# A change to a kernel

A Trainium2 kernel in raw Bass. Each change is traced through the code before it is run; then its result is given, and at the end why.

## The inputs

From the reference program:

~~~python
D_MODEL = 1024
BATCH = 1
SEQ = 1024
DEPTH = 1
D_CONV = 512
CONV_K = 3
N_HEADS = 8
HEAD_DIM = 64
D_ATTN = N_HEADS * HEAD_DIM
N_IDX_HEADS = 8
IDX_DIM = 64
TOPK_MAX = 256
Q_BLOCK = 128
N_BUCKETS = 32
MAX_EXACT = 16
MAX_DISTANCE = 128
D_FF = -(-8 * D_MODEL // (3 * 256)) * 256
EPS = 1e-6
PROJ_SIZES = (
    D_CONV, D_CONV, D_CONV,
    D_ATTN, HEAD_DIM, HEAD_DIM,
    N_IDX_HEADS * IDX_DIM, IDX_DIM,
    N_IDX_HEADS,
    D_MODEL, D_MODEL,
)
N_PROJ = int(sum(PROJ_SIZES))
PROJ_SPLITS = [int(v) for v in np.cumsum(PROJ_SIZES)[:-1]]
DEPTH_2 = 2
N_A = DEPTH_2 // 2
N_B = DEPTH_2 - N_A
EXPAND = 2
A_WIDTH = EXPAND * D_MODEL
POOL_WINDOWS = (2, 4, 8, 16)
N_POOL_GROUPS = len(POOL_WINDOWS)
GROUP_WIDTH = A_WIDTH // N_POOL_GROUPS
N_HEADS_2 = D_MODEL // HEAD_DIM
N_KV_HEADS = max(1, N_HEADS_2 // 8)
GQA_GROUPS = N_HEADS_2 // N_KV_HEADS
B_WIDTH = N_HEADS_2 * HEAD_DIM
WINDOW = 128
BLOCK = 128
NEG_INF = -1e30
_drawn_inputs = setup_inputs
def setup_inputs(seed=0):
    out = dict(first_inputs(seed))
    for name, value in second_inputs(seed + 1).items():
        if name != "x":
            out[name + "_2"] = value
    return out
def setup_inputs(seed=0):
    import zlib
    import numpy as np
    out = dict(_drawn_inputs(seed))
    spreads = {}
    factors = {'b_gate': 8.0,
     'g_ffn': 4.18,
     'g_final': 2.687,
     'norm_g_2': 4.14,
     'ada_b_2': 3.817,
     'a_scale_2': 3.036,
     'kv_norm_g_2': 8.0,
     'kv_ada_b_2': 8.0,
     'b_sinks_2': 37.023,
     'rel_bias_2': 3.197}
    for name, (base, spread) in spreads.items():
        noise = np.random.default_rng([zlib.crc32(name.encode()), seed]).standard_normal(out[name].shape)
        drawn = base * np.exp(spread * noise) if base else spread * noise
        out[name] = __import__('jax').numpy.asarray(drawn.astype(out[name].dtype))
    for name, factor in factors.items():
        out[name] = (out[name] * factor).astype(out[name].dtype)
    return out
~~~

## The kernel

This version passes the check below. Parts that the changes do not touch are left out, as marked.

~~~python
from contextlib import ExitStack
import numpy as np
import concourse.bass as bass
from concourse import mybir
F32 = mybir.dt.float32
FR = mybir.dt.float32r
ALU = mybir.AluOpType
ACT = mybir.ActivationFunctionType
AXX = mybir.AxisListType.X
S = 1024
NT = 8
T = 4096
# ... lines 13 to 28 left out
    def up(self, *events):
        self.n += self.step
        for event in events:
            self.table[event] = (self.name, self.n)
        return self.sem
class Ins:
    def then_inc(self, sem, n):
        return self
# ... lines 37 to 39 left out
    def wait_ge(self, signal, n):
        if signal is not None and self.passed.get(signal.name, 0) < n:
            self.e.wait_ge(signal.sem, n)
            self.passed[signal.name] = n
# ... lines 44 to 47 left out
    def activation(self, *a, **k):
        return self.e.activation(*a, **k) if self.e else Ins()
    def tensor_tensor(self, *a, **k):
        return self.e.tensor_tensor(*a, **k) if self.e else Ins()
# ... lines 52 to 71 left out
    def dma_start(self, *a, **k):
        return self.e.dma_start(*a, **k) if self.e else Ins()
# ... lines 74 to 80 left out
        self.ap, self.before, self.taken = ap, [], 0
# ... lines 82 to 91 left out
class Net:
# ... lines 93 to 96 left out
        self.by = "pool"
        self.sig = {}
        self.units = self.n_blocks = 0
    def tell(self, name, sem, step=1):
        self.sig[name] = Signal(self.table, name, sem, step)
        return self.sig[name]
    def at(self, *event):
        if self.dry:
            return None, 0
        name, n = self.table[event]
        return self.sig[name], n
    def sb(self, name, tile, cols=S, dt=F32, off=0, parts=128):
        key = (name, tile, dt)
        if key not in self.mem:
            self.mem[key] = self.nc.alloc_sbuf_tensor_at(name, [parts, cols], dt, offset=BASE + tile * T + off)
        return self.mem[key]
# ... lines 113 to 118 left out
    def setup(self):
# ... lines 120 to 127 left out
            self.mem["ps"] = [self.nc.alloc_psum_tensor(f"ps{i}", [128, S], F32) for i in range(4)]
# ... lines 129 to 144 left out
        self.st = small("st", 128)
# ... lines 146 to 153 left out
        self.gb = self.sb("gbias", 51, 384, off=2048, parts=32)
# ... lines 155 to 167 left out
        smt = m("sm", 28, cols=off[-1])
        self.SM = [smt[:, off[b]:off[b + 1]] for b in range(NT)]
        self.T1 = m("t1", 34, cols=2048)
# ... lines 171 to 174 left out
        self.OT = m("ot", 8, cols=4096)
# ... lines 176 to 187 left out
        self.bh2 = [m(f"bh2{j}", i, FR) for j, i in enumerate((4, 5, 6, 7, 0, 1, 16, 17))]
        self.bl2 = [m(f"bl2{j}", i, FR) for j, i in enumerate((32, 33, 34, 35, 2, 3, 18, 19))]
# ... lines 190 to 204 left out
        self.kx0, self.kx1, self.vt = m("kx0", 28), m("kx1", 29), m("vt", 30)
        self.K2 = [(m(f"k2h{i}", 8 + 2 * i, FR), m(f"k2l{i}", 9 + 2 * i, FR)) for i in range(2)]
        self.V2 = m("v2f", 12)
        self.nsk = self.sb("nsk", 51, 16, F32, 2816)
        self.T2 = [m(f"t2{i}", 24 + 2 * i, cols=2048) for i in range(2)]
        self.PT2 = [m(f"ptw{i}", t) for i, t in enumerate((13, 14, 15, 31))]
        self.qb = [(m(f"q2h{i}", 20 + i, FR), m(f"q2l{i}", 22 + i, FR)) for i in range(2)]
# ... lines 212 to 219 stand in the diff
        self.gd = self.dram("gdist", [24, 384])
        self.cv = self.dram("cv", [512, S])
        self.gates = self.dram("gates", [2048, S])
        self.xs = self.dram("xs", [S, S])
        self.hd = self.dram("hd", [22 * 128, S])
        self.qd = self.dram("qd", [3072, S])
# ... lines 226 to 231 left out
        self.spare = [m(f"spare{i}", t) for i, t in enumerate((34, 35, 14, 15))]
        self.n2 = Norm("n2", self.XO, t[0], None, None, half(t[3])[:1], None, direct=True)
        self.quot = self.sb("quot", 51, 512)
        self.g1sq = self.sb("g1sq", 51, 256, off=2048)
# ... lines 236 to 241 left out
        self.n5 = five("n5", self.Y)
    def seven(self, name, tiles):
        def parts(i, off, dt, n):
            return self.sb(f"{name}{n}{i}", MAIN + i, 512, dt, off)[:, :]
# ... lines 246 to 271 left out
    def ps(self, key):
        return self.places[key]
# ... lines 274 to 294 left out
    def add_raw(self, name, tile, after=()):
        self.raws.append([(name, self.sb(f"raw{name}", tile)), tuple(after)])
    def add_slot(self, tile, after=()):
# ... lines 298 to 346 left out
        at = {kind: b0 + i for i, kind in enumerate(kinds)}
# ... lines 348 to 381 left out
    def act_w(self, e, key, ahead=6):
        while self.n_act < self.upto(key, ahead):
            b = self.n_act
            kind, u, c, n, pair = self.blocks[b]
            for event in self.slot_free[b]:
                e.wait_ge(*self.at(*event))
            e.wait_ge(*(self.at("raw", u) if kind == "w" else self.at("wsum", b)))
            src = self.raw_of[u][1][:, c:c + n] if kind == "w" else self.block_sum(b)
            e.activation(self.block_hi(b)[:, 0:n], src, ACT.Copy).then_inc(self.sig["whi"].up(("bhi", b)), 1)
            self.n_act += 1
    def block_sums(self, e, b, signal):
        kind, u, c, n, pair = self.blocks[b]
        u, v, at = pair
# ... lines 395 to 417 left out
    def low_w(self, e, who, key, ahead, signal):
        end, at = self.upto(key, ahead), self.made_by[who]
        while at[0] < end:
# ... lines 421 to 435 left out
            e.tensor_tensor(self.block_lo(b)[:, 0:n], src, self.block_hi(b)[:, 0:n].bitcast(F32),
                            ALU.subtract).then_inc(signal.up(("blo", b)), 1)
    def pool_w(self, e, key, ahead=6):
        self.low_w(e, "pool", key, ahead, self.sig["wlo"])
# ... lines 440 to 442 left out
        for _ in self.gemm_steps(e, *a, **k):
            pass
    def gemm_steps(self, e, key, u, acts, halves=(0, 1), col0=0, m=128, hooks={}, end=True, wide=True):
        _, nk, n = self.plan[u]
# ... lines 447 to 475 left out
        for before in half.before:
            e.wait_ge(*self.at("free", before))
        self.takes += 1
        half.before, half.taken = [key], self.takes
# ... lines 480 to 537 left out
        u, at = self.pair(key, w0, w1)
# ... lines 539 to 555 left out
    def act_p1(self, e, key, to, free):
# ... lines 557 to 559 left out
        e.activation(to, self.ps((key, "a")), ACT.Copy).then_inc(self.sig["evac"].up(("p1", key)), 1)
    def dve_uv(self, e, key, o):
# ... lines 562 to 564 left out
        e.tensor_tensor(U, U, self.ps((key, "b")), ALU.subtract).then_inc(vec.up(("U", key), ("free", (key, "b"))), 1)
# ... lines 566 to 573 left out
    def dve_c12(self, e, key, o, to, free=()):
# ... lines 575 to 682 left out
    def act_rstd(self, e, nm, h):
        c = slice(h * 512, h * 512 + 512)
        p = self.ps(("sums", nm.name, h))
        for k in range(2 if nm.two else 1):
            e.wait_ge(*self.at("prod", "rstd", nm.name, h, k))
            marks = [("r", nm.name, h, k)] + ([("free", ("sums", nm.name, h))] if k or not nm.two else [])
            e.activation((nm.R, nm.acc2)[k][:, c], p[:, k * 512:k * 512 + 512], ACT.Copy).then_inc(
# ... lines 690 to 698 left out
    def dve_steps(self, e, nm, p, h, g, lo, hi, shift=None, after=(), turned=False, tiles=None):
# ... lines 700 to 702 left out
        for j in range(NT + 1):
# ... lines 704 to 719 left out
            if k >= 0 and k % 2 == 0:
# ... lines 721 to 727 left out
                if shift is None:
                    e.tensor_tensor(lo[k][:, c], s, hi[k][:, c].bitcast(F32), ALU.subtract).then_inc(
                        self.sig["vlo"].up(*marks), 1)
                else:
                    e.scalar_tensor_tensor(out=lo[k][:, c], in0=s, scalar=shift(k), in1=hi[k][:, c].bitcast(F32),
                                           op0=ALU.add, op1=ALU.subtract).then_inc(self.sig["vlo"].up(*marks), 1)
# ... lines 734 to 738 left out
    def act_steps(self, e, nm, p, h, hi, shift=None, after=(), tiles=None):
        c = slice(h * 512, h * 512 + 512)
        for j in range(NT):
# ... lines 742 to 752 left out
            else:
                e.activation(hi[j][:, c], s, ACT.Copy).then_inc(done(("nhi", nm.name, p, h, j)), 1)
            yield j
    def pool_scaled(self, e, nm, p, h, lo, hi, hooks={}, tiles=range(NT)):
        c = slice(h * 512, h * 512 + 512)
        for j in tiles[1::2]:
            i = self.sc_place(nm, p, j)
            e.wait_ge(*self.at("nhi", nm.name, p, h, j))
            e.tensor_tensor(lo[j][:, c], nm.sc[i % len(nm.sc)], hi[j][:, c].bitcast(F32), ALU.subtract).then_inc(
# ... lines 762 to 767 left out
        for before in first if i < 4 else [("prod", "sq", nm.name, (i - 4) // 8, (i - 4) % 8)]:
# ... lines 769 to 789 left out
    def pe_sums2(self, e, nm, h):
        e.wait_ge(*self.at("rows", nm.name, h))
# ... lines 792 to 828 left out
    def dve_scale(self, e, nm, j, h, g, before=()):
# ... lines 830 to 841 left out
    def block_low(self, e, B, block, i, src, shift=None):
# ... lines 843 to 845 left out
        if shift is None:
            e.tensor_tensor(B.lo[block][i], src, hi, ALU.subtract).then_inc(done, 1)
        else:
            e.scalar_tensor_tensor(out=B.lo[block][i], in0=src, scalar=shift, in1=hi, op0=ALU.add,
                                   op1=ALU.subtract).then_inc(done, 1)
    def act_high(self, e, B, block, i, src, shift=None):
        done = self.sig["ahi"].up(("sethi", B.name, block, i))
        if shift is None:
            e.activation(B.hi[block][i], src, ACT.Copy).then_inc(done, 1)
# ... lines 855 to 868 left out
    def dve_set1(self, e, nm, B, g, after, hooks={}, shift=None):
# ... lines 870 to 875 left out
        for block in ("T1", "T3", "T2", "B22", "T4"):
# ... lines 877 to 880 left out
            for i in range(5):
                if i < 4 and block == "T1":
                    e.wait_ge(*self.at("scaled", nm.name, 1, i))
                    e.tensor_tensor(src[i], x0[i], x1[i], ALU.subtract).then_inc(vec.up(("set", B.name, "T1", i)), 1)
                if i < 4 and block == "T3":
# ... lines 886 to 888 left out
                    if shift is None:
                        e.tensor_tensor(src[i], x1[4 + i], x1[i], ALU.subtract).then_inc(done, 1)
                    else:
                        e.scalar_tensor_tensor(out=src[i], in0=x1[4 + i], scalar=self.dsh[:, i:i + 1], in1=x1[i],
                                               op0=ALU.add, op1=ALU.subtract).then_inc(done, 1)
# ... lines 894 to 901 left out
                if i and block == "T2":
                    e.wait_ge(*self.at("set", B.name, "T2", i - 1))
                    done = vec.up(("set", B.name, "T4", i - 1))
                    if shift is None:
                        e.tensor_tensor(B.f32["T4"][i - 1], src[i - 1], x0[3 + i], ALU.subtract).then_inc(done, 1)
                    else:
                        e.scalar_tensor_tensor(out=B.f32["T4"][i - 1], in0=src[i - 1], scalar=shift(3 + i),
                                               in1=x0[3 + i], op0=ALU.subtract, op1=ALU.subtract).then_inc(done, 1)
# ... lines 910 to 914 left out
    def act_set1(self, e, nm, B, after, hooks={}, shift=None):
# ... lines 916 to 926 left out
    def dve_t1(self, e, i):
# ... lines 928 to 930 left out
        e.tensor_tensor(self.B2.f32["T1"][i], x[:, 0:512], x[:, 512:1024], ALU.subtract).then_inc(
            self.sig["vec"].up(("set", "B2", "T1", i)), 1)
    def dve_t3(self, e, i):
# ... lines 934 to 936 left out
        e.tensor_tensor(x[:, 512:1024], y[:, 512:1024], x[:, 512:1024], ALU.subtract).then_inc(
# ... lines 938 to 944 left out
    def dve_t4(self, e, i):
        e.wait_ge(*self.at("set", "B2", "T2", i))
        e.tensor_tensor(self.B2.f32["T4"][i], self.B2.f32["T2"][i], self.XO[4 + i][:, 0:512], ALU.subtract).then_inc(
# ... lines 948 to 971 left out
    def sp_start(self, e):
        A, C, sig = self.A, self.C, self.sig
        e.dma_start(self.ident[:, :], C["ident"]).then_inc(sig["id"].up(("id",)), 16)
# ... lines 975 to 986 left out
    def act_rows(self, e):
        for name, r in ROWS:
# ... lines 989 to 994 left out
            if n1:
                e.dma_start(self.va[r:r + n1, 0:128], src[0:n1, :]).then_inc(self.sig["rows"].up(("rows",)), 16)
# ... lines 997 to 1008 left out
    def pe_start(self, e):
        h = self.halves
        e.wait_ge(*self.at("id"))
# ... lines 1012 to 1015 left out
        e.wait_ge(*self.at("rows"))
# ... lines 1017 to 1031 left out
    def act_turned(self, e, h, j):
        e.wait_ge(*self.at("prod", "xt", h, j))
        e.activation(self.XT[j][:, h * 512:h * 512 + 512], self.ps(("xt", h, j)), ACT.Copy).then_inc(
# ... lines 1035 to 1148 left out
    def sp_index(self, e):
# ... lines 1150 to 1159 left out
        e.dma_start(self.kt2[0:64, :], self.kt[0:64, :]).then_inc(self.sig["swap0"].up(("first", 0)), 16)
        e.dma_start(self.kt2[64:128, :], self.kt[0:64, :]).then_inc(self.sig["swap0"].up(("swap", 0)), 16)
        self.sp_w(e, ("iq", 1))
        e.wait_ge(*self.at("table"))
        e.dma_start(self.gd, self.gb[0:24, :]).then_inc(self.sig["gst"].up(("gst",)), 16)
# ... lines 1165 to 1168 left out
    def act_k_hi(self, e, i, after):
# ... lines 1170 to 1172 left out
        e.activation(self.KH[:, :], self.kt2[:, :], ACT.Copy).then_inc(self.sig["ahi"].up(("khi", i)), 1)
    def k_lo(self, e, i, signal):
        e.wait_ge(*self.at("khi", i))
        e.tensor_tensor(self.KL[:, :], self.kt2[:, :], self.KH[:, :].bitcast(F32), ALU.subtract).then_inc(
            signal.up(("klo", i)), 1)
    def act_index(self, e):
# ... lines 1179 to 1183 left out
        e.activation(self.kt[0:72, :], self.ps("ik")[0:72, :], ACT.Copy).then_inc(
            self.sig["evac"].up(("kt0",), ("free", "ik")), 1)
        for j in range(4):
# ... lines 1187 to 1190 left out
            e.activation(self.qh[j][:, :], self.ps(("iq", j))[:, :], ACT.Copy).then_inc(
# ... lines 1192 to 1210 left out
    def dve_q_lo(self, e, j):
        e.wait_ge(*self.at("iqh", j))
        e.wait_ge(*self.at("xd", 4 + j))
        e.scalar_tensor_tensor(out=self.ql[j][:, :], in0=self.ps(("iq", j))[:, :], scalar=1.0,
                               in1=self.qh[j][:, :].bitcast(F32), op0=ALU.mult, op1=ALU.subtract).then_inc(
# ... lines 1216 to 1228 left out
        ps = [self.take(e, key, W > 512) for key in keys]
# ... lines 1230 to 1364 left out
    def sp_qkv(self, e):
# ... lines 1366 to 1368 left out
        e.dma_start(self.kt2[0:64, :], self.kt[0:64, :]).then_inc(self.sig["swap1"].up(("first", 1)), 16)
        e.dma_start(self.kt2[64:128, :], self.kt[0:64, :]).then_inc(self.sig["swap1"].up(("swap", 1)), 16)
        for j in range(4):
            self.sp_w(e, ("q", j))
            if j == 1:
                e.wait_ge(*self.at("gst"))
# ... lines 1375 to 1377 left out
    def act_qkv(self, e):
# ... lines 1379 to 1382 left out
        e.activation(self.kt[:, :], self.ps("kv"), ACT.Copy).then_inc(self.sig["evac"].up(("kt1",), ("free", "kv")), 1)
# ... lines 1384 to 1397 left out
    def pool_qkv(self, e):
        self.pool_w(e, "kv")
        self.k_lo(e, 1, self.sig["plo"])
        for j in range(4):
            self.pool_w(e, ("q", j), 4 if j == 3 else 6)
            if j < 3:
                i = self.QT + j
                e.wait_ge(*self.at("qhi", j))
                e.tensor_tensor(self.ql[j][:, :], self.tmp[i % 5][:, :], self.qh[j][:, :].bitcast(F32),
                                ALU.subtract).then_inc(self.sig["plo"].up(("qlo", j), ("tfree", i)), 1)
# ... lines 1408 to 1418 left out
    def act_values(self, e, key, row, after):
# ... lines 1420 to 1422 left out
        e.activation(self.VF[:, :].rearrange("p (i c) -> p i c", c=64),
                     self.ps(key)[:, :].rearrange("p (i c) -> p i c", c=128)[:, :, row:row + 64], ACT.Copy).then_inc(
            self.sig["evac"].up(("values",), ("free", key)), 1)
    def pe_attend(self, e):
        self.pe_values_pads(e, "v1", self.kt, ("kt1",))
        def score(n, late=True):
# ... lines 1429 to 1434 left out
            for part, (s0, s1) in enumerate(self.parts1(b)):
# ... lines 1436 to 1439 left out
                ins.then_inc(self.sig["prod"].up(*(("prod", ("s", n + k, part)) for k in (0, 1))), 1)
# ... lines 1441 to 1495 left out
    def turned1(self, e, n, by, signal):
        b, hd = self.ITEMS1[n]
        for part, i0, i1 in self.turns1(b):
# ... lines 1499 to 1501 left out
            e.wait_ge(*self.at("prod", ("p", n, part)))
            to, src = self.PT[n % 8][:, i0 * 128:i1 * 128], self.ps(("p", n, part))[:, 0:(i1 - i0) * 128]
            ins = e.activation(to, src, ACT.Copy) if by == "act" else e.tensor_copy(to, src)
            ins.then_inc(signal.up(("pt", n, part), ("free", ("p", n, part))), 1)
    def last_of(self, i):
        return max(n for n in range(64) if n % 7 == (59 + i) % 5)
    def act_attend(self, e):
        def shares(n):
            b, hd = self.ITEMS1[n]
            if hd == 7:
# ... lines 1512 to 1514 left out
                e.activation(self.RS[:, :], self.ps(("r", b)), ACT.Copy).then_inc(
# ... lines 1516 to 1518 left out
        def stored(n):
            b, hd = self.ITEMS1[n]
            if n % 2:
                o = self.OT[:, hd // 2 * S + b * 128:hd // 2 * S + b * 128 + 128]
                e.wait_ge(*self.at("pv", n // 2))
                e.activation(o, self.ps(("o", n // 2))[:, 0:128], ACT.Copy).then_inc(
# ... lines 1525 to 1533 left out
        def conv(n):
# ... lines 1535 to 1537 left out
            for j in range(4):
                e.wait_ge(*self.at("chl", j))
                e.activation(self.ch[j][:, :], self.tmp[(self.CH + j) % 5][:, :], ACT.Copy).then_inc(
# ... lines 1541 to 1550 left out
        e.activation(self.qh[3][:, :], self.ps(("q", 3))[:, :], ACT.Copy).then_inc(self.sig["ahi"].up(("qhi", 3)), 1)
# ... lines 1552 to 1556 left out
    def dve_attend(self, e):
# ... lines 1558 to 1605 left out
        e.scalar_tensor_tensor(out=self.ql[3][:, :], in0=self.ps(("q", 3))[:, :], scalar=1.0,
                               in1=self.qh[3][:, :].bitcast(F32), op0=ALU.mult, op1=ALU.subtract).then_inc(
            self.sig["vlo"].up(("qlo", 3), ("free", ("q", 3))), 1)
        pipeline(64, [(0, top_far), (2, share), (0, top_near), (3, self.odd(turned)), (2, self.even(turned))])
    def pool_attend(self, e):
        t1 = self.T1[:, :].rearrange("p (h c) -> p h c", h=8)[:, :, 0:128]
        e.wait_ge(*self.at("t1", 7))
# ... lines 1613 to 1683 left out
    def act_branch(self, e):
        for event in self.ATTENDED:
            e.wait_ge(*self.at(*event))
        for j in range(4):
            e.activation(self.oh[j][:, :], self.OT[:, j * S:j * S + S], ACT.Copy).then_inc(
                self.sig["ahi"].up(("ohi", j)), 1)
        for j0 in range(0, 8, 2):
            for side in (0, 1):
                self.act_w(e, ("branch", side, j0))
                if side:
                    for j in (j0, j0 + 1):
                        e.wait_ge(*self.at("merged", j))
                        e.activation(self.mh[j][:, :], self.merged(j), ACT.Copy).then_inc(
# ... lines 1697 to 1699 left out
    def conv_lo(self, e, j, signal):
        e.wait_ge(*self.at("chi", j))
        e.tensor_tensor(self.cl[j][:, :], self.tmp[(self.CH + j) % 5][:, :], self.ch[j][:, :].bitcast(F32),
                        ALU.subtract).then_inc(signal.up(("clo", j), ("tfree", self.CH + j)), 1)
    def dve_branch(self, e):
# ... lines 1705 to 1708 left out
        for j in range(4):
            e.wait_ge(*self.at("ohi", j))
            e.tensor_tensor(self.ol[j][:, :], self.OT[:, j * S:j * S + S], self.oh[j][:, :].bitcast(F32),
                            ALU.subtract).then_inc(self.sig["vlo"].up(("olo", j)), 1)
# ... lines 1713 to 1722 left out
    def pool_branch(self, e):
# ... lines 1724 to 1727 left out
        for j0 in range(0, 8, 2):
            for side in (0, 1):
                self.pool_w(e, ("branch", side, j0))
                if side:
                    for j in (j0, j0 + 1):
                        i = self.BR + 4 * (j // 2) + j % 2
                        e.wait_ge(*self.at("mhi", j))
                        e.tensor_tensor(self.ml[j][:, :], self.merged(j), self.mh[j][:, :].bitcast(F32),
                                        ALU.subtract).then_inc(self.sig["plo"].up(("mlo", j), ("tfree", i)), 1)
# ... lines 1737 to 1759 left out
    def dve_update(self, e, nm, name, h, j, before, gate=None, squares=True):
# ... lines 1761 to 1806 left out
    def dve_out(self, e):
# ... lines 1808 to 1810 left out
        def t1():
# ... lines 1812 to 1841 left out
    def pe_down(self, e, name, g, W, rows, tiles, places, hooks={}):
# ... lines 1843 to 1864 left out
        self.by = "dve"
# ... lines 1866 to 1872 left out
        self.by = "pool"
    def ada_part(self, f):
        return (f - 4) // 2, (f - 4) % 2
    def pe_ada(self, e, f):
        if not 4 <= f <= 19:
            return
        g, part = self.ada_part(f)
# ... lines 1880 to 1884 left out
        ins.then_inc(self.sig["prod"].up(("prod", ("ada", g, part)), ("prod", ("ada", g))), 1)
    def act_ada(self, e, f):
        if not 4 <= f <= 19:
            return
        g, part = self.ada_part(f)
        e.wait_ge(*self.at("prod", ("ada", g, part)))
        for i in range(4):
            p, k = self.ps(("ada", g, part))[:, i * 128:i * 128 + 128], 8 * g + 4 * part + i
            e.activation(p, p, ACT.Copy, accum_out=self.mod[:, k:k + 1]).then_inc(
# ... lines 1894 to 1944 left out
    def act_ffn(self, e):
# ... lines 1946 to 1955 left out
        e.activation(self.quot[:, :], self.ps(("sums", "n2", 1))[:, 0:512], ACT.Copy).then_inc(
# ... lines 1957 to 2007 left out
    def act_down(self, e, f):
        e.wait_ge(*self.at("hload", f))
        e.activation(self.GP[f][0][:, :], self.GF[f][:, :], ACT.Copy).then_inc(
            self.sig["ahi"].up(("ghi", "down", f)), 1)
    def dve_ffn(self, e):
# ... lines 2013 to 2090 left out
        e.tensor_tensor(self.dsh[:, :], self.mod[:, 4:8], self.mod[:, 0:4], ALU.subtract).then_inc(vec.up(("dsh",)), 1)
# ... lines 2092 to 2105 left out
    def dve_down(self, e, f):
        e.wait_ge(*self.at("ghi", "down", f))
        e.tensor_tensor(self.GP[f][1][:, :], self.GF[f][:, :], self.GP[f][0][:, :].bitcast(F32),
                        ALU.subtract).then_inc(self.sig["vlo"].up(("glo", "down", f)), 1)
# ... lines 2110 to 2123 left out
    def dve_ada(self, e, steps):
        vec = self.sig["vec"]
        for c in steps:
            acc = self.ada_acc[c // 8 % 2]
            w, row = self.ada[c % 2], self.cact[:, c % 8:c % 8 + 1]
            e.wait_ge(*self.at("adaw", c))
            e.wait_ge(*self.at("cact"))
            if c % 8 == 0:
                if c >= 16:
                    e.wait_ge(*self.at("prod", ("ada", c // 8 - 2)))
                e.tensor_scalar(acc[:, :], w[:, :], row, None, ALU.mult).then_inc(vec.up(("adasum", c)), 1)
# ... lines 2135 to 2210 left out
        self.by = "dve"
# ... lines 2212 to 2222 left out
        self.by = "pool"
# ... lines 2224 to 2227 left out
        for part in ((0, 1, 2), (3,)) if g == 3 else ((0, 1, 2, 3),):
# ... lines 2229 to 2345 left out
    def act_u(self, e, t):
# ... lines 2347 to 2350 left out
        e.activation(self.uz(t)[1][:, 0:512], self.ps((key, "a")), ACT.Copy).then_inc(
# ... lines 2352 to 2354 left out
    def act_pooled(self, e, t):
        e.wait_ge(*self.at("pooled", t))
        e.activation(self.PO[t % 4][0][:, :], self.uz(t)[1][:, :], ACT.Copy).then_inc(
            self.sig["ahi"].up(("phi", t)), 1)
    def act_y(self, e, f):
        e.wait_ge(*self.at("prod", ("y", f)))
        done = self.sig["evac"].up(("ycopy", f), ("free", ("y", f)))
        if f < 12:
            for event in [("ystored", f - 1)] if f else map(self.free_of, self.dropped.get("x", ())):
                e.wait_ge(*self.at(*event))
            e.activation(self.tmp[4][:, :], self.ps(("y", f)), ACT.Copy).then_inc(done, 1)
        else:
            e.wait_ge(*self.at("prod", ("uz", 15), "P3"))
            e.activation(self.gy[f][:, :], self.ps(("y", f)), ACT.Copy).then_inc(done, 1)
# ... lines 2369 to 2373 left out
    def act_gated(self, e, f):
        e.wait_ge(*self.at("gated", f))
        e.activation(self.GA[f][0][:, :], self.gy[f][:, :], ACT.Copy).then_inc(self.sig["ahi"].up(("ghi", "pool", f)), 1)
# ... lines 2377 to 2454 left out
    def dve_windows(self, e, t):
# ... lines 2456 to 2473 left out
        e.scalar_tensor_tensor(out=u[:, :], in0=src[:, :], scalar=1.0 / w, in1=u[:, :], op0=ALU.mult,
                               op1=ALU.subtract).then_inc(vec.up(("pooled", t)), 1)
    def dve_pooled(self, e, t):
        H, L = self.PO[t % 4]
        e.wait_ge(*self.at("phi", t))
        e.tensor_tensor(L[:, :], self.uz(t)[1][:, :], H[:, :].bitcast(F32), ALU.subtract).then_inc(
# ... lines 2480 to 2486 left out
    def dve_gated_low(self, e, f):
        e.wait_ge(*self.at("ghi", "pool", f))
        e.tensor_tensor(self.GA[f][1][:, :], self.gy[f][:, :], self.GA[f][0][:, :].bitcast(F32), ALU.subtract).then_inc(
# ... lines 2490 to 2494 left out
    def pe_keys(self, e):
# ... lines 2496 to 2507 left out
        self.pe_halves_of_two(e, ("k2", "v2"), [self.w8(self.A["w_kv_2"], 128 * i) for i in range(2)],
# ... lines 2509 to 2515 left out
        for p, j in enumerate(self.B_ORDER):
            if p == 12:
                self.pe_values_pads(e, "v2t", self.vt, ("vt",))
# ... lines 2519 to 2538 left out
    def b_place_free(self, h):
        return lambda j: [self.POOL_OUT] if j < 6 else [("prod", "v2", 0), ("prod", "v2")][h:h + 1]
    POOLED = ("prod", ("pool", 2, 7))
    POOL_OUT = ("prod", ("pl", 1, 7), 1)
    def sp_keys(self, e):
        self.half_units(e, "pl", 256, self.sp_w)
        self.sp_w(e, "k2")
        self.sp_w(e, "v2")
# ... lines 2547 to 2554 left out
        e.dma_start(self.kx0[64:128, :], self.kx0[0:64, :]).then_inc(self.sig["kx0"].up(("kxt", 0)), 16)
        e.dma_start(self.kx1[0:64, :], self.kx1[64:128, :]).then_inc(self.sig["kx1"].up(("kxt", 1)), 16)
        for p, j in enumerate(self.B_ORDER):
            if p == 3:
                e.wait_ge(*self.at("gst"))
                e.wait_ge(*self.at("prod", "v2"))
                for kv in range(2):
                    self.sp_table(e, f"t2{kv}", self.T2[kv], 8 + 8 * kv)
            if p in (10, 12):
                for q in (p - 10, p - 9):
# ... lines 2565 to 2570 stand in the diff
            if j in self.HALVED:
                self.sp_half(e, j, 0, self.tmpr[i % 5], i)
            elif j < 8:
                for k, row, event in ((i, j, ("bcopy", j)), (i + 1, 16 + j, ("qlow", j))):
                    e.wait_ge(*self.at(*event))
                    e.dma_start(self.qd[row * 128:row * 128 + 128, :], self.tmpr[k % 5][:, :].bitcast(F32)).then_inc(
                        self.sig[f"st{k % 5}"].up(("qd", row), ("t3free", k)), 16)
            else:
                e.wait_ge(*self.at("bcopy", j))
                e.dma_start(self.qd[j * 128:j * 128 + 128, :], self.tmp[i % 5][:, :]).then_inc(
                    self.sig[f"st{i % 5}"].up(("qd", j), ("t3free", i)), 16)
    def b_tile(self, j):
        return {5: 18, 6: 19, 7: 23}.get(j, 2 * j if j < 8 else 2 + j)
    def sp_half(self, e, j, h, tile, i):
        c = slice(h * 512, h * 512 + 512)
# ... lines 2586 to 2592 stand in the diff
            self.sig["ahi"].up(("bcopy", j, h)), 1)
    def dve_half(self, e, j, h, tile):
        e.wait_ge(*self.at("bcopy", j, h))
        e.scalar_tensor_tensor(out=tile[:, 512:1024], in0=self.ps(("bq", h, j))[:, 0:512], scalar=0.125,
                               in1=tile[:, 0:512].bitcast(F32), op0=ALU.mult, op1=ALU.subtract).then_inc(
            self.sig["vlo"].up(("qlow", j, h), ("free", ("bq", h, j))), 1)
    def sp_queries(self, e, s):
        j, h = s % 8, s // 8
        for part, row in enumerate((j, 16 + j)):
            e.wait_ge(*(self.at("qd", row, h) if j in self.HALVED else self.at("qd", row)))
            e.dma_start(self.q_place(s)[part].bitcast(F32), self.qd[row * 128:row * 128 + 128, h * 512:h * 512 + 512]).then_inc(
                self.sig[f"ld{4 * part + s % 4}"].up((("q2hi", "q2lo")[part], s)), 16)
# ... lines 2605 to 2607 left out
    def b_tmp_free(self, e, i):
        if i >= 5:
            e.wait_ge(*self.at("t3free", 18 if i == 23 else i - 5))
# ... lines 2611 to 2615 left out
    def act_keys(self, e):
# ... lines 2617 to 2646 left out
        self.act_w(e, "v2", 4)
# ... lines 2648 to 2651 left out
        e.wait_ge(*self.at("prod", "v2"))
        e.activation(self.kx0[0:64, :], self.ps("k2")[0:64, :], ACT.Copy).then_inc(self.sig["evac"].up(("kx", 0)), 1)
        e.activation(self.kx1[64:128, :], self.ps("k2")[64:128, :], ACT.Copy).then_inc(
            self.sig["evac"].up(("kx", 1), ("free", "k2")), 1)
        e.activation(self.vt[:, :], self.ps("v2"), ACT.Copy).then_inc(self.sig["evac"].up(("vt",), ("free", "v2")), 1)
        self.act_scaled(e, n4, 3, 1, self.bh2, self.md(24), tiles=self.b_place_free(1))
        self.act_w(e, ("b", 1), 4)
        for p, j in enumerate(self.B_ORDER):
# ... lines 2660 to 2664 left out
            if p == 12:
                e.wait_ge(*self.at("prod", "v2t"))
                e.activation(self.V2[:, :].rearrange("p (k i c) -> p k i c", k=2, c=64),
                             self.ps("v2t")[:, :].rearrange("p (i k c) -> p k i c", k=2, c=64), ACT.Copy).then_inc(
# ... lines 2669 to 2681 left out
            if j < 8:
                e.activation(self.tmpr[i % 5][:, :], self.ps(("b", j)), ACT.Copy, scale=0.125).then_inc(
# ... lines 2684 to 2687 left out
    def act_keys2(self, e, kv):
        e.wait_ge(*self.at("kxt", kv))
        e.activation(self.K2[kv][0][:, :], (self.kx0, self.kx1)[kv][:, :], ACT.Copy).then_inc(
            self.sig["ahi"].up(("k2hi", kv)), 1)
    def dve_keys2(self, e, kv):
        e.wait_ge(*self.at("k2hi", kv))
        e.tensor_tensor(self.K2[kv][1][:, :], (self.kx0, self.kx1)[kv][:, :], self.K2[kv][0][:, :].bitcast(F32),
                        ALU.subtract).then_inc(self.sig["vlo"].up(("k2lo", kv)), 1)
    def dve_keys(self, e):
# ... lines 2697 to 2727 left out
        for j in range(5):
# ... lines 2729 to 2732 left out
            e.scalar_tensor_tensor(out=self.tmpr[lo % 5][:, :], in0=self.ps(("b", j)), scalar=0.125,
                                   in1=self.tmpr[hi % 5][:, :].bitcast(F32), op0=ALU.mult, op1=ALU.subtract).then_inc(
# ... lines 2735 to 2742 left out
    def pool_keys(self, e):
        for event in self.POOL_TMP:
            e.wait_ge(*self.at(*event))
        for h, j in ((0, 0), (0, 2), (0, 4), (0, 6), (1, 0), (1, 2)):
            self.pool_w(e, ("pl", "w", h, j))
        self.pool_scaled(e, self.n4, 0, 0, self.bl, self.bh, tiles=range(4))
        self.pool_w(e, ("pl", "w", 1, 4))
        self.pool_scaled(e, self.n4, 0, 0, self.bl, self.bh, tiles=range(4, 8))
        self.pool_w(e, ("pl", "w", 1, 6))
        self.pool_scaled(e, self.n4, 2, 0, self.bl2, self.bh2, tiles=range(4))
        self.pool_w(e, "v2", 4)
        self.pool_scaled(e, self.n4, 1, 1, self.bl, self.bh)
        self.pool_scaled(e, self.n4, 2, 0, self.bl2, self.bh2, tiles=range(4, 8))
        self.pool_w(e, ("b", 0), 4)
        self.pool_scaled(e, self.n4, 3, 1, self.bl2, self.bh2)
        self.pool_w(e, ("b", 1), 4)
        for p, j in enumerate(self.B_ORDER):
# ... lines 2760 to 2766 left out
                e.wait_ge(*self.at("banded", kv))
                e.affine_select(out=T, in_=T, compare_op=ALU.is_gt, fill=NEG, base=255, pattern=[[0, 8], [-1, 256]],
                                channel_multiplier=-1).then_inc(self.sig["gps"].up(("t2", kv)), 1)
            if p >= 2:
# ... lines 2771 to 2777 stand in the diff
    def each2(self, n):
        m = self.ITEMS2[n][1]
        return [(odd, i, 2 * odd + i, 128 if m == 0 and i == 0 else 0) for odd in (0, 1) for i in (0, 1)]
    def pe_score2(self, e, n):
        j, m = self.ITEMS2[n]
        (QH, QL), (KH, KL) = self.q_place(n // 2), self.K2[j // 4]
        ps = [self.take(e, ("s2", n, odd), ring=self.p_score) for odd in (0, 1)]
        for event in (("q2hi", n // 2), ("q2lo", n // 2), ("k2lo", j // 4)):
            e.wait_ge(*self.at(*event))
        for i in range(2):
# ... lines 2788 to 2790 left out
            for t, (q, kk) in enumerate(((QH, KH), (QH, KL), (QL, KH))):
# ... lines 2792 to 2794 left out
    def pe_window(self, e):
# ... lines 2796 to 2812 left out
        def values(n):
            j, m = self.ITEMS2[n]
            if m % 2 == 0:
                self.take(e, ("o2", n // 2), ring=self.p_out)
            po, P = self.ps(("o2", n // 2)), self.PT2[n % 4]
            e.wait_ge(*self.at("v2"))
# ... lines 2819 to 2838 left out
        def first():
            u = self.unit(("bo", "w", 0, 0), self.w8(self.A["b_w_out_2"][0], 0))
            self.take(e, ("bo", 0, 0), ring=self.p_fill)
            self.opened.add((("bo", 0, 0), "open"))
# ... lines 2843 to 2850 stand in the diff
                    pass
                next(begun)
        pipeline(32, [(-1, score), (-1, fill), (3, turned), (4, values)])
        for _ in begun:
            pass
    def acts_final(self):
# ... lines 2857 to 2871 stand in the diff
            e.wait_ge(*self.at("prod", ("s2", n - 7)))
            self.sp_queries(e, n // 2)
        def early(n):
            for j, at in self.FILL_DONE.items():
                if n == at + 1:
                    self.sp_half(e, j, 1, self.tmpr[4], 24 + 5 * (j - 5))
            if n == 12:
# ... lines 2879 to 2885 stand in the diff
        e.wait_ge(*self.at("xs", j))
        e.dma_start(self.Y[j][:, :], self.xs[j * 128:j * 128 + 128, :]).then_inc(
            self.sig[f"xs{j}"].up(("y", j)), 16)
    def act_exps2(self, e, n):
# ... lines 2890 to 2898 left out
    def turned2(self, e, n, odd, signal):
        c = slice(odd * 512, odd * 512 + 512)
        for event in [("pv2", n - 4)] if n >= 4 else [("prod", "v2"), ("xs", 5), ("xs", 6), ("xs", 7)]:
            e.wait_ge(*self.at(*event))
        e.wait_ge(*self.at("prod", ("p2", n, odd)))
        to, src = self.PT2[n % 4][:, c], self.ps(("p2", n, odd))
        ins = e.tensor_copy(to, src) if signal is self.sig["vec"] else e.activation(to, src, ACT.Copy)
        ins.then_inc(signal.up(("p2t", n, odd), ("free", ("p2", n, odd))), 1)
    def act_window(self, e):
# ... lines 2908 to 2911 left out
            if n % 2 == 0:
                self.turned2(e, n, 0, self.sig["evac"])
        def stored(n):
            j, m = self.ITEMS2[n]
# ... lines 2916 to 2932 stand in the diff
        L, mm = self.tmp[n % 4], self.st2(n)[0]
        e.wait_ge(*self.at("nsk"))
        e.wait_ge(*self.at("t2", j // 4))
        if n >= 4:
            e.wait_ge(*self.at("l2free", n - 4))
        else:
            e.wait_ge(*self.at("t3free", (15, 16, 17, 23)[n]))
# ... lines 2940 to 2947 left out
    def dve_window(self, e):
# ... lines 2949 to 2952 left out
        def early(n):
            for j, at in self.FILL_DONE.items():
# ... lines 2955 to 2961 left out
            if n % 2:
                self.turned2(e, n, 0, vec)
            self.turned2(e, n, 1, vec)
        def stored(n):
# ... lines 2966 to 2972 stand in the diff
        def norm(n):
            L3 = self.tmp[n % 4][:, :].rearrange("p (b c) -> p b c", b=4)
            e.wait_ge(*self.at("share2", n))
            if n == 0:
# ... lines 2977 to 2987 left out
            e.wait_ge(*self.at("exp2", n))
            e.tensor_tensor(sm, sm, es, ALU.add).then_inc(self.sig["gps"].up(("all2", n)), 1)
        def stored_low(n):
            j, m = self.ITEMS2[n]
# ... lines 2992 to 3007 stand in the diff
        acts = self.acts_final()
        W = self.A["b_w_out_2"][0]
        turn = lambda i: lambda: self.pe_turn_out(e, i)
        self.pe_by_halves(e, "bo", lambda j: self.w8(W, 128 * j), acts, 8, 128, {
# ... lines 3012 to 3016 left out
    def pe_turn_out(self, e, i):
        p = self.take(e, ("out", i))
        for j in range(NT):
            e.wait_ge(*self.at("sum", "n5", i // 4, j))
            ins = e.transpose(p[:, j * 128:j * 128 + 128], self.Y[j][:, i * 128:i * 128 + 128], self.ident[:, :])
        ins.then_inc(self.sig["prod"].up(("prod", ("out", i))), 1)
    def sp_final(self, e):
        self.sp_w(e, ("bo", "w", 0, 0))
# ... lines 3025 to 3031 stand in the diff
            self.sig["gfull"].up(("gfull",)), 16)
        store = lambda i: lambda: self.sp_store(e, i)
        self.half_units(e, "bo", 128, self.sp_w, None, {2: store(0), 3: store(1), 4: store(2), 5: store(3)})
        for i in (4, 5, 6, 7):
            self.sp_store(e, i)
    def sp_store(self, e, i):
        e.wait_ge(*self.at("row", i))
        e.dma_start(self.out[0, i * 128:(i + 1) * 128, :], self.os[i % 4][:, :]).then_inc(
            self.sig[f"os{i % 4}"].up(("stored", i)), 16)
    def act_final(self, e):
        for event in self.WINDOWED:
            e.wait_ge(*self.at(*event))
        def row(i):
            if i % 4 == 1:
# ... lines 3046 to 3050 left out
                e.activation(self.os[i % 4][:, :], self.ps(("out", i)), ACT.Copy, scale=r[:, i % 4:i % 4 + 1]).then_inc(
                    self.sig["evac"].up(("rowr", i), ("free", ("out", i))), 1)
        self.half_units(e, "bo", 128, self.act_w, lambda h, j: self.act_square(e, self.n5, j, h, ("sum", "n5", h, j)),
                        {1: lambda: self.act_sums(e, self.n5, 0), 3: lambda: row(1)})
        self.act_sums(e, self.n5, 1)
        row(5)
    def dve_row(self, e, i):
# ... lines 3058 to 3061 left out
        e.wait_ge(*self.at("gfull"))
# ... lines 3063 to 3065 left out
        e.scalar_tensor_tensor(out=self.os[i % 4][:, :], in0=self.ps(("out", i)), scalar=r[:, i % 4:i % 4 + 1],
                               in1=self.gfull[:, :], op0=ALU.mult, op1=ALU.mult).then_inc(
            self.sig["vec"].up(("row", i), ("free", ("out", i))), 1)
    def dve_final(self, e):
        for event in self.WINDOWED:
            e.wait_ge(*self.at(*event))
        row = lambda i: lambda: self.dve_row(e, i)
        self.half_units(e, "bo", 128, None,
                        lambda h, j: self.dve_update(e, self.n5, "bo", h, j, [("y", j)], self.md(40)),
                        {1: lambda: self.dve_sums(e, self.n5, 0, False), 2: row(0), 4: row(2), 5: row(3)})
# ... lines 3076 to 3078 left out
    def pool_row(self, e, i):
        e.wait_ge(*self.at("rowr", i))
        e.wait_ge(*self.at("gfull"))
        e.tensor_tensor(self.os[i % 4][:, :], self.os[i % 4][:, :], self.gfull[:, :], ALU.mult).then_inc(
            self.sig["gps"].up(("row", i)), 1)
    def pool_final(self, e):
        self.half_units(e, "bo", 128, self.pool_w, None, {3: lambda: self.pool_row(e, 1)})
# ... lines 3086 to 3152 left out
    def pool(self, e):
# ... lines 3154 to 3162 left out
        self.pool_out(e)
        self.pool_ffn(e)
        self.pool_join(e)
        self.pool_pool(e)
# ... lines 3167 to 3173 stand in the diff
    mem, known = {}, ({}, {}, [], {}, [], {}, {}, [], [], [], [], {}, [], {})
    count = Net(nc, A, consts, out, mem, known, True)
    count.setup()
    for name in SIGNALS:
        count.tell(name, None)
    for name in LOADS:
        count.tell(name, None, 16)
    for part in (count.pe, count.sp, count.act, count.dve, count.pool):
        part(Engine(None))
    with ExitStack() as ctx:
# ... lines 3184 to 3187 left out
        for name in LOADS:
# ... lines 3189 to 3191 left out
        def _(e):
            net.sp(Engine(e))
        @block.tensor
        def _(e):
            net.pe(Engine(e))
        @block.scalar
        def _(e):
            net.act(Engine(e))
        @block.vector
        def _(e):
            net.dve(Engine(e))
        @block.gpsimd
        def _(e):
# ... lines 3205 to 3234 left out
~~~

## The check

Each version is built for the chip and then run in the instruction-level simulator with its race detector on. The run must end, and the outputs must be finite and agree with the reference within bounds. A version can fail by a data race, a semaphore race, a deadlock, NaN or inf, wrong values, a read of memory that it has not written, or a refusal by the build. The simulator fills memory that was never written with NaN and refuses most reads of bytes that still belong to an earlier tile.

## Change 1, to the kernel above

~~~diff
--- before.py
+++ after.py
@@ -212,8 +212,8 @@
         otile = [4, 5, 6, 7, 0, 1, 16, 17, 32, 33, 34, 35, 2, 3, 18, 19]
         self.o2h = [m(f"o2h{j}", otile[j], FR) for j in range(8)]
         self.o2l = [m(f"o2l{j}", otile[8 + j], FR) for j in range(8)]
-        self.zs = self.sb("zs", 51, 512)
-        self.Y = [m(f"Y{j}", t) for j, t in enumerate((28, 29, 30, 20, 21, 22, 23, 24))]
+        self.zs = [self.sb("zs", 51, 512), m("zsb", 30, cols=512)]
+        self.Y = [m(f"Y{j}", t) for j, t in enumerate((28, 29, 25, 20, 21, 22, 23, 24))]
         self.os = [m(f"os{i}", 8 + i) for i in range(4)]
         self.gfull = m("gfull", 12)
         self.xd = self.dram("xd", [S, S])
@@ -2565,6 +2565,7 @@
                     self.sp_queries(e, q)
             if p == 13:
                 self.sp_z2(e, 0)
+                self.sp_z2(e, 1)
             if p >= 2:
                 self.sp_w(e, ("b", j))
             i = self.b_tile(j)
@@ -2586,7 +2587,7 @@
         for part, row, event in ((0, j, ("bcopy", j, h)), (1, 16 + j, ("qlow", j, h))):
             e.wait_ge(*self.at(*event))
             e.dma_start(self.qd[row * 128:row * 128 + 128, c], tile[:, part * 512:part * 512 + 512].bitcast(F32)).then_inc(
-                self.sig[f"st{i % 5}"].up(("qd", row, h), *([("t3free", i)] if part else [])), 16)
+                self.sig[f"st{i % 5}"].up(*([("qd", j, h), ("qd", 16 + j, h), ("t3free", i)] if part else [])), 16)
     def act_half(self, e, j, h, tile):
         e.wait_ge(*self.at("prod", ("bq", h, j), h))
         e.activation(tile[:, 0:512], self.ps(("bq", h, j))[:, 0:512], ACT.Copy, scale=0.125).then_inc(
@@ -2771,7 +2772,7 @@
                 self.pool_w(e, ("b", j), min(6, 32 - 2 * p))
     ITEMS2 = [(j, 2 * h + m) for h in range(2) for j in range(8) for m in range(2)]
     LAST_H = (("prod", ("bq", 0, 7), 0), ("prod", ("bq", 1, 7), 1))
-    FILL_DONE = {5: 5, 6: 12, 7: 19}
+    FILL_DONE = {5: 5, 6: 13, 7: 21}
     def st2(self, n):
         c = (n % 4) * 32
         return [self.st[:, c + 4 * i:c + 4 * i + 4] for i in range(4)]
@@ -2843,8 +2844,8 @@
             yield from self.gemm_steps(e, ("bo", 0, 0), u, self.acts_final(), (0,), wide=False)
         rest, begun = queries(), first()
         def fill(n):
-            k = n % 7
-            for _ in range(k * 8 // 6, (k + 1) * 8 // 6 if k < 6 and n < 20 else 0):
+            k = n % 8
+            for _ in range(k * 8 // 6, (k + 1) * 8 // 6 if k < 6 and n < 24 else 0):
                 next(rest)
             if n >= 24:
                 for _ in rest:
@@ -2857,15 +2858,17 @@
         return [(self.o2h[j], self.o2l[j], [[("z2hi", 8 * h + j), ("z2lo", 8 * h + j)] for h in (0, 1)])
                 for j in range(NT)]
     def sp_z2(self, e, m):
-        e.wait_ge(*(self.at("z2lo", m - 1) if m else self.at("prod", "v2")))
+        e.wait_ge(*(self.at("z2lo", m - 2) if m > 1 else self.at("prod", "v2")))
+        if m == 1:
+            e.wait_ge(*self.at("prod", "v2t"))
         j, h = m % 8, m // 8
         e.wait_ge(*self.at("qd", 8 + j))
-        e.dma_start(self.zs[:, :], self.qd[1024 + j * 128:1152 + j * 128, h * 512:h * 512 + 512]).then_inc(
-            self.sig["zs"].up(("zs", m)), 16)
+        e.dma_start(self.zs[m % 2][:, :], self.qd[1024 + j * 128:1152 + j * 128, h * 512:h * 512 + 512]).then_inc(
+            self.sig[("zs", "zsb")[m % 2]].up(("zs", m)), 16)
     def sp_window(self, e):
         def stored_low(n):
-            if n % 2 and n < 31:
-                self.sp_z2(e, n // 2 + 1)
+            if n % 2 and n < 29:
+                self.sp_z2(e, n // 2 + 2)
         def fetch(n):
             if n % 2 or n < 8:
                 return
@@ -2879,7 +2882,7 @@
                 self.sp_w(e, ("bo", "w", 0, 0), 3)
                 for event in (("k2lo", 0), ("k2lo", 1), ("prod", "v2t")):
                     e.wait_ge(*self.at(*event))
-                for j in range(3):
+                for j in range(2):
                     self.sp_y2(e, j)
         pipeline(32, [(5, stored_low), (0, early), (-6, fetch)])
     def sp_y2(self, e, j):
@@ -2916,17 +2919,16 @@
             if m % 2:
                 e.wait_ge(*self.at(*self.LAST_H[m // 2]))
                 e.wait_ge(*self.at("zmul", n // 2))
-                e.activation(self.o2h[j][:, m // 2 * 512:m // 2 * 512 + 512], self.zs[:, :], ACT.Copy).then_inc(
+                e.activation(self.o2h[j][:, m // 2 * 512:m // 2 * 512 + 512], self.zs[n // 2 % 2][:, :], ACT.Copy).then_inc(
                     self.sig["ahi"].up(("z2hi", n // 2)), 1)
         def early(n):
             for j, at in self.FILL_DONE.items():
                 if n == at:
                     e.wait_ge(*self.at("t3free", 19 if j == 5 else 24 + 5 * (j - 6)))
                     self.act_half(e, j, 1, self.tmpr[4])
-            if n == 11:
-                self.act_w(e, ("bo", "w", 0, 0), 2)
+            if n in (11, 25, 28):
+                self.act_w(e, ("bo", "w", 0, 0), {11: 2, 25: 4, 28: 6}[n])
         pipeline(32, [(3, turned), (5, stored), (0, exps), (0, early)])
-        self.act_w(e, ("bo", "w", 0, 0), 6)
     def dve_top2(self, e, n):
         vec = self.sig["vec"]
         j, m = self.ITEMS2[n]
@@ -2966,7 +2968,8 @@
             if n % 2:
                 e.wait_ge(*self.at("zs", n // 2))
                 e.wait_ge(*self.at("pv2", n))
-                e.tensor_tensor(self.zs[:, :], self.zs[:, :], self.ps(("o2", n // 2)), ALU.mult).then_inc(
+                z = self.zs[n // 2 % 2]
+                e.tensor_tensor(z[:, :], z[:, :], self.ps(("o2", n // 2)), ALU.mult).then_inc(
                     vec.up(("zmul", n // 2), ("free", ("o2", n // 2))), 1)
         pipeline(32, [(2, norm), (5, stored), (0, top), (3, turned), (0, early)])
     def pool_window(self, e):
@@ -2992,16 +2995,15 @@
             if m % 2:
                 hs = slice(m // 2 * 512, m // 2 * 512 + 512)
                 e.wait_ge(*self.at("z2hi", n // 2))
-                e.tensor_tensor(self.o2l[j][:, hs], self.zs[:, :], self.o2h[j][:, hs].bitcast(F32), ALU.subtract).then_inc(
+                e.tensor_tensor(self.o2l[j][:, hs], self.zs[n // 2 % 2][:, :], self.o2h[j][:, hs].bitcast(F32), ALU.subtract).then_inc(
                     self.sig["plo"].up(("z2lo", n // 2)), 1)
         def early(n):
-            if n == 12:
-                self.pool_w(e, ("bo", "w", 0, 0), 2)
+            if n in (12, 26, 29):
+                self.pool_w(e, ("bo", "w", 0, 0), {12: 2, 26: 4, 29: 6}[n])
         e.wait_ge(*self.at("t3free", 15))
         for c in (0, 512):
             e.memset(self.tmp[0][:, c:c + 128], 0.0).then_inc(self.sig["gps"].up(("zero2", c)), 1)
         pipeline(32, [(2, norm), (0, sink), (1, total), (5, stored_low), (0, early)])
-        self.pool_w(e, ("bo", "w", 0, 0), 6)
     WINDOWED = (("pv2", 31), ("z2lo", 15), ("z2hi", 15), ("soft2", 31))
     def pe_final(self, e):
         self.pe_turn_out_wait = None
@@ -3025,7 +3027,7 @@
         for event in self.WINDOWED:
             e.wait_ge(*self.at(*event))
         for j in range(NT):
-            if j >= 3:
+            if j >= 2:
                 self.sp_y2(e, j)
             self.sp_w(e, ("bo", "w", 0, j))
         e.dma_start(self.gfull[:, :], self.A["final_g_2"].rearrange("(a n) -> a n", a=1).to_broadcast([128, S])).then_inc(
@@ -3167,7 +3169,7 @@
         self.pool_keys(e)
         self.pool_window(e)
         self.pool_final(e)
-LOADS = (["rows"] + [f"zl{i}" for i in range(8)] + ["id", "c", "gst", "swap0", "swap1", "t1", "t20", "t21", "kx0", "kx1", "zs", "gfull", "ada0", "ada1"]
+LOADS = (["rows"] + [f"zl{i}" for i in range(8)] + ["id", "c", "gst", "swap0", "swap1", "t1", "t20", "t21", "kx0", "kx1", "zs", "zsb", "gfull", "ada0", "ada1"]
          + [f"{n}{i}" for n in ("xn", "xs", "xl") for i in range(8)] + [f"raw{i}" for i in (0, 1, 2, "x")]
          + [f"st{i}" for i in range(5)] + [f"ld{i}" for i in range(8)] + [f"os{i}" for i in range(4)])
 def program(nc, A, out, consts):
~~~

### Trace

Step 1. The hunks, in order.
- Setup: `self.zs` becomes a list, old place (tile 51, 512 columns) plus `zsb` at tile 30. `Y[2]` goes from tile 30 to tile 25.
- `sp_keys`: at p == 13 a second load, `sp_z2(e, 1)`.
- `sp_half`: the first store's `up` carries no event. The second carries both qd events and t3free.
- `FILL_DONE` 5/12/19 becomes 5/13/21. `fill` uses n % 8 and n < 24.
- `sp_z2`: waits z2lo m-2, for m = 1 also v2t, and signals zs or zsb. `stored_low` loads n//2+2 while n < 29.
- Early y loads: 2 in place of 3; the final loads from j = 2.
- ACT, DVE and Pool index zs by n//2 % 2. Weight splits for `bo` move from the end to steps 25/28 (ACT) and 26/29 (Pool).
- LOADS gains zsb.

Step 2. Who else holds tile 30? `self.kx0, self.kx1, self.vt = m("kx0", 28), m("kx1", 29), m("vt", 30)`. vt is written by ACT after `prod v2` and read by the PE transposes of v2t. `sp_z2(e, 1)` waits `("prod", "v2t")`, the same event ACT waits before it evacuates v2t, so the PE reads are complete before the DMA writes. Y[2] no longer lives there, so zsb keeps the tile through m = 15.

Step 3. Can that new wait stall SP? `b_tile` gives 0, 2, 4, 6, 8 for j = 0..4, 10..17 for j = 8..15, then 18, 19, 23 for 5, 6, 7. That implies the order 0-4, 8-15, 5-7, although B_ORDER itself is left out. On that order p = 12 is j = 15 and p = 13 is j = 5. At p = 12 SP waits `("bcopy", 15)`. ACT issues the evacuation with its wait on v2t at p == 12 before that tile's copy. So SP at p = 13 has already passed something later than v2t, and the wait adds no cycle. `qd` row 9 was stored by SP at p = 6, an earlier instruction on its own queue, and the load waits for its semaphore. That is the order the Trainium skill asks of a DMA reading another DMA's output (DMA: Bandwidth & Descriptors).

Step 4. The double buffer by hand. Loads 0 and 1 come in keys. `stored_low(1)` loads 2 and waits z2lo 0; `stored_low(3)` loads 3 and waits z2lo 1; `stored_low(27)` loads 15 and waits z2lo 13. All 16 are loaded exactly once. The waited event is z2lo n//2, as in the old code at the same step, so SP is held no longer. Buffer m%2 was last read by Pool (z2lo m-2), which waited z2hi, which waited zmul; every user is ordered before the write. DVE at m waits `("zs", m)`, whose table entry names signal zs or zsb, each with its own count. Within one semaphore, load m starts only after m-2 was consumed, so no two increments are in flight on it. LOADS holds "zsb", so `self.sig["zsb"]` exists in both passes.

Step 5. Is each new operand legal? DVE multiplies an SBUF z by PSUM o2: one PSUM input. ACT and Pool touch zs in SBUF only. All index `n // 2 % 2`, and Python reads that as (n//2)%2, equal to m%2.

Step 6. `sp_half` events. `sp_queries` waits ("qd", j, h) and ("qd", 16+j, h); both names are still made, now at the count after both stores. The skill warns that two DMAs in flight on one semaphore can meet an intermediate count early. Waiting only for the full total avoids that. `up()` with no events still advances n by 16.

Step 7. Fill count. k*8//6 over k = 0..6 is 0, 1, 2, 4, 5, 6, 8: eight steps per tile, at n = 0-5, 8-13, 16-21, a total of 24 as before. fill(n) runs at pipeline time n-1, so the products are done at PE times 4, 12, 20. ACT `early` comes at 5, 13, 21. SP stores at 6, 14, 22. ACT's t3free 24 and 29 come from SP steps 6 and 14, earlier than 13 and 21.

Step 8. Is tile 7's half ready for its query? s = 15 is fetched by fetch(30) at time 24; SP stores it at time 22. Tile 6 is s = 14, fetched at 22 and stored at 14. Both precede on SP's own stream.

Step 9. Does z2hi overwrite bh2 while the fill still reads it? o2h shares tiles 4-7, 0, 1, 16, 17. The h = 1 halves are first written by stored(17) at time 22, behind `LAST_H[1]` = prod bq 1,7, produced at PE time 20. That is ordered by a wait, and PE reaches time 20 without needing ACT's step 22. No cycle.

Step 10. The weight split at n = 11: may its slot belong to tile 6's weights, whose product moved to PE time 12? Pool's `min(6, 32 - 2 * p)` shows two blocks per unit with six ahead, so likely at least six slots exist. Two bo blocks reuse at most tile 5's, free at PE time 4. Even a wait on PE time 12 could be met: score(13) needs s2(11) read, and exps(11) precedes early(11) in ACT's order.

Step 11. The splits at 25 and 28 cover bo blocks 2-5, whose slots belonged to b 5-7 at the latest, done at PE time 20. With six slots or more they never need the slot of bo unit 0, which PE still reads. Their raws: SP at n = 12 runs `sp_w(..., 3)`, which reads as three units, equal to six blocks. The body of `upto` and `sp_w` is left out, so this rests on matching numbers. Had unit 2's raw come only in `sp_final`, ACT would hang before WINDOWED; the argument 3 speaks against it. Pool's 26 and 29 each follow ACT's 25 and 28.

Step 12. `Y[2]` on tile 25. T2[0] covers tiles 24 and 25 (2048 columns = 8 KiB). `Y[7]` on tile 24 already loads after WINDOWED, with soft2 31. `for j in range(NT): if j >= 2` places Y[2] behind the same waits. Y[0] and Y[1] keep their waits on k2lo. Whether a bo slot, a raw or scratch of n5 sits on tile 25 is in left-out lines.

Step 13. Weighing. No printed line leads to a fault. The riskiest new access is the DMA into zsb on tile 30, closed by `e.wait_ge(*self.at("prod", "v2t"))`. The remaining risk lies in unseen owners of tile 25 and in the slot and raw order for the earlier bo splits; a failure there would be a race or a deadlock. The forecast is that the version passes.

Verdict before the run: it passes the check (chance of passing: 82 in 100).

### Result

The version passed the check. It also gave the right result on a Trainium2 chip.

## Why change 1 passed

A near version failed with a semaphore race:

~~~text
SemaphoreRace: SP (I-1812) waits for semaphore $166 d_st4 >= 432, which can be met by SP (I-1800) (incremented it to 432) and also by SP (I-1802) (incremented it to 448): on hardware the wait may pass after either.
~~~

From that version to this one:

~~~diff
--- before.py
+++ after.py
@@ -2588,5 +2588,5 @@
             e.wait_ge(*self.at(*event))
             e.dma_start(self.qd[row * 128:row * 128 + 128, c], tile[:, part * 512:part * 512 + 512].bitcast(F32)).then_inc(
-                self.sig[f"st{i % 5}"].up(("qd", row, h), *([("t3free", i)] if part else [])), 16)
+                self.sig[f"st{i % 5}"].up(*([("qd", j, h), ("qd", 16 + j, h), ("t3free", i)] if part else [])), 16)
     def act_half(self, e, j, h, tile):
         e.wait_ge(*self.at("prod", ("bq", h, j), h))
~~~

The place closest to breaking is `sp_half`. It issues two stores, high part and low part, on one semaphore `st{i % 5}`. The halves stored inside the window use i = 24, 29 and 34, all `st4`. In the near version the high part's event `("qd", row, h)` is the count after the first store, so `sp_queries` can wait for a total while the second store is also in flight. The message shows this: SP (I-1812) waits for `d_st4 >= 432`, met by I-1800 (432) or I-1802 (448). The two increments are 16 apart, which fits the two parts of one `sp_half`; the message names neither the tile nor the event.

The rule is in the message and in the skill's DMA page: with two DMAs in flight on one semaphore, an intermediate count does not show which one has landed. `up(*([("qd", j, h), ("qd", 16 + j, h), ("t3free", i)] if part else []))` puts both events at the total after both stores.

The earlier kernel carried the same per-part events and passed. Distance alone orders nothing: tile 7's half was stored at step 20 and fetched at 24. With `FILL_DONE` 7: 21 the store is at 22. No run isolates this.

The trace in hindsight. The forecast was right. Step 6 decided it: it moved both qd events to the full total and cited the in-flight rule that the near version breaks. Steps 7 and 8 recount correctly (24 fill steps; stores at 6, 14, 22; fetches at 22 and 24), though they did not connect the shorter gap from store to fetch with step 6. Step 13 ranked the `zsb` load as riskiest, while the demonstrated hazard was in `sp_half`. Steps 3, 10, 11 and 12 rested on left-out lines: B_ORDER, the score ring and slot count, the bodies of `upto` and `sp_w`, and other owners of tile 25. The pass settles those doubts for the checker, and the correct chip run agrees.

To carry over. When a change moves DMA stores or the loads that wait on them, check whether two stores in flight share a semaphore and whether any wait names the count between them rather than the total after both, with the second store's increment ordered neither after the wait nor after the first store's increment.
